# A change to a kernel

A Trainium2 kernel in raw Bass. Each change is traced through the code before it is run; then its result is given, and at the end why.

## The inputs

From the reference program:

~~~python
D_MODEL = 1024
BATCH = 1
SEQ = 512
DEPTH = 1
SSM_WIDTH = 512
SSM_GROUP = 16
SSM_GROUPS = SSM_WIDTH // SSM_GROUP
SSM_STATE = 64
DT_MIN = 0.001
DT_MAX = 0.1
N_HEADS = 8
N_KV_HEADS = 2
HEAD_DIM = 64
Q_PER_KV = N_HEADS // N_KV_HEADS
ATTN_WIDTH = N_HEADS * HEAD_DIM
KV_WIDTH = N_KV_HEADS * HEAD_DIM
WINDOW = 128
BLOCK = 128
SPLITS = (SSM_WIDTH,
          SSM_WIDTH + ATTN_WIDTH,
          SSM_WIDTH + ATTN_WIDTH + KV_WIDTH,
          SSM_WIDTH + ATTN_WIDTH + 2 * KV_WIDTH,
          SSM_WIDTH + ATTN_WIDTH + 2 * KV_WIDTH + D_MODEL)
IN_COLS = SSM_WIDTH + ATTN_WIDTH + 2 * KV_WIDTH + 2 * D_MODEL
N_GROUPS = 4
EXPERTS_PER_GROUP = 4
N_EXPERTS = N_GROUPS * EXPERTS_PER_GROUP
TOP_K = 2
D_EXPERT = 256
EPS = 1e-6
NEG = -1e30
kernel_name = "hybrid_s5_swa_sink_hmoe"
~~~

The reference program's inputs, by name, type and shape:

~~~text
x: float32 [1, 512, 1024]
norm_mix: float32 [1, 1024]
w_in: float32 [1, 1024, 3328]
ssm_lam_re: float32 [1, 32, 64]
ssm_lam_im: float32 [1, 32, 64]
ssm_log_dt: float32 [1, 32]
ssm_b_re: float32 [1, 32, 64, 16]
ssm_b_im: float32 [1, 32, 64, 16]
ssm_c_re: float32 [1, 32, 16, 64]
ssm_c_im: float32 [1, 32, 16, 64]
ssm_d: float32 [1, 512]
w_ssm_glu_val: float32 [1, 512, 1024]
w_ssm_glu_gate: float32 [1, 512, 1024]
q_norm: float32 [1, 64]
k_norm: float32 [1, 64]
attn_sinks: float32 [1, 8]
w_attn_up: float32 [1, 512, 1024]
w_out: float32 [1, 1024, 1024]
norm_ffn: float32 [1, 1024]
w_coarse: float32 [1, 1024, 4]
w_fine: float32 [1, 1024, 16]
w_expert_up: float32 [1, 16, 1024, 512]
w_expert_down: float32 [1, 16, 256, 1024]
~~~

## The kernel

This version passes the check below. Parts that the changes do not touch are left out, as marked.

~~~python
import math
from contextlib import ExitStack
import concourse.bass as bass
from concourse import mybir
F32 = mybir.dt.float32
F32R = mybir.dt.float32r
I32 = mybir.dt.int32
U32 = mybir.dt.uint32
ALU = mybir.AluOpType
ACT = mybir.ActivationFunctionType
AX_X = mybir.AxisListType.X
P = 128
# ... lines 13 to 19 left out
def hybrid_layer(nc, x, norm_mix, w_in, lam_re, lam_im, log_dt, b_re, b_im, c_re, c_im, d_skip,
# ... lines 21 to 24 left out
    TT = SEQ // P
# ... lines 26 to 39 left out
    NG = w_coarse.shape[2]
    NE = w_fine.shape[2]
    EPG = NE // NG
# ... lines 43 to 51 left out
    h2_rows = nc.dram_tensor("h2_rows", [SEQ, D], F32, kind="Internal").ap()
    out_rows = out[0]
    with ExitStack() as ctx:
        def sb(name, shape, dt=F32):
            return ctx.enter_context(nc.sbuf_tensor(name, shape, dt))
        def sem(name):
            return ctx.enter_context(nc.semaphore(name))
# ... lines 59 to 66 left out
        n_front = sum(sizes[name] for name in front)
        arenas = [sb("arena_front", [P, n_front]), sb("arena_back", [P, sum(sizes.values()) - n_front])]
# ... lines 69 to 72 left out
        def part(name, start, size, /, **dims):
            o = at[name] + start
            v = arenas[0][:, o:o + size] if name in front else arenas[1][:, o - n_front:o - n_front + size]
            if dims:
                v = v.rearrange("row (%s) -> row %s" % (" ".join(dims), " ".join(dims)),
                                **{k: d for k, d in list(dims.items())[1:]})
            return v
# ... lines 80 to 136 left out
        x2T = [part("rot", 512 * i, 512, k=4, n=P) for i in range(2)]
# ... lines 138 to 150 left out
        ident = sb("ident", [P, P])
        before = sb("before", [P, P], F32R)
        ones = sb("ones", [P, P], F32R)
        slot_no = sb("slot_no", [P, CAP])
        neg_dist = sb("neg_dist", [P, 2, 2 * P], F32R)
        dist_raw = part("rot", 0, 2 * P)
        slope_eye = rounded("slope_eye", "ga", SLOT - 4 * P, [P, 4, P])
        tok_id = sb("tok_id", [P, TT])
        par_i = sb("par_i", [P, 1], I32)
        par = sb("par", [P, 3])
        half_col = sb("half_col", [P, 16])
        halfpi = sb("halfpi", [P, 1])
        d_col = sb("d_col", [P, CT_])
        qg = sb("qg", [P, 3])
        sink = sb("sink", [P, HEADS])
        ssq = sb("ssq", [P, 3 * TT])
        gain_col = sb("gain_col", [P, DC])
        rstd = sb("rstd", [P, 2 * TT])
        qss = sb("qss", [P, 2 * TT, HEADS])
        qrs = sb("qrs", [P, 2 * TT, HEADS])
        ldt = sb("ldt", [ST, 2, 2])
        prm = sb("prm", [P, 7, ST])
        b_raw = spart("Sre", 0, 512, f=2, s=ST, h=GCH)
        c_raw = spart("Sim", 0, 512, f=2, c=CT_, p=STATE)
        c_exp = part("ga", 0, 1024, f=2, c=CT_, g=2, p=STATE)
        pw = sb("pw", [P, 2, SUB + 1, ST])
        pw_down = sb("pw_down", [P, 2, SUB - 1, ST])
        e1 = sb("e1", [P, 2, 3, ST])
        sc_t = sb("sc_t", [P, 6, ST])
        et = part("rot", 0, 4 * SPC * CH // 2, f=4, s=SPC, n=CH // 2)
# ... lines 181 to 186 stand in the diff
        lg = part("att", 400, GT * EPG, g=GT, e=EPG)
        below = part("att", 480, GT * EPG, g=GT, e=EPG)
        kept = part("att", 560, TT * NE, t=TT, e=NE)
        top = part("att", 624, GT)
        best_group = part("att", 644, TT * NG, t=TT, g=NG)
        both_sums = part("att", 660, 4 * TT, f=4, t=TT)
        chosen = rounded("chosen", "att", 704, [P, TT, NE])
        tg = rounded("tg", "att", 1024, [P, NE, TT, 4])
        pos = sb("pos", [P, NE, TT])
        flag_f = sb("flag_f", [P, 1])
        flag = sb("flag", [1, 1], I32)
        idx_all = sb("idx_all", [P, NE], U32)
        idx_half = sb("idx_half", [P, 2, NE - HALVED], U32)
        gate_all = sb("gate_all", [P, NE])
        idx = sb("idx", [P, 2], U32)
        gate = sb("gate", [P, 1])
# ... lines 203 to 206 left out
        sc = [bank("sc0"), bank("sc1")]
# ... lines 208 to 225 left out
        pj_free = [sem("pj_free0"), sem("pj_free1")]
        tp_free = [sem("tp_free0"), sem("tp_free1")]
        uT_done, u4_loaded = sem("uT_done"), sem("u4_loaded")
        qk_evac, qk_var, qk_rstd, qk_norm = sem("qk_evac"), sem("qk_var"), sem("qk_rstd"), sem("qk_norm")
        v_done, qT_done = sem("v_done"), sem("qT_done")
        gates_done = sem("gates_done")
        sc_full, m_ready, exp_done, p_done = (sem(n) for n in ("sc_full", "m_ready", "exp_done", "p_done"))
        slopes_done = sem("slopes_done")
        sum_ready = sem("sum_ready")
        pT_done, av_done = sem("pT_done"), sem("av_done")
        prm_act, prm_dve = sem("prm_act"), sem("prm_dve")
        rows_done, cexp_done, bbd_done = (sem(n) for n in ("rows_done", "cexp_done", "bbd_done"))
# ... lines 238 to 244 stand in the diff
        x2_done = sem("x2_done")
        n2_done, h2_scaled, h2T_done, lg_full = (sem(n) for n in ("n2_done", "h2_scaled", "h2T_done", "lg_full"))
        h2_stored = [sem(f"h2_stored{t}") for t in range(TT)]
        r_dve, r_act, r_pe = sem("r_dve"), sem("r_act"), sem("r_pe")
        route_done, flag_done = sem("route_done"), sem("flag_done")
        dve_chain, pool_chain = sem("dve_chain"), sem("pool_chain")
        pick_done, idx_full, idx_done = (sem(n) for n in ("pick_done", "idx_full", "idx_done"))
        gathered = [sem("gathered0"), sem("gathered1")]
        x2_stored, y_added = sem("x2_stored"), sem("y_added")
        half_added = [sem("half_added0"), sem("half_added1")]
        xt_full, xt_done, th_done, act_done = (sem(n) for n in ("xt_full", "xt_done", "th_done", "act_done"))
        up_high_done, up_low_done = sem("up_high_done"), sem("up_low_done")
# ... lines 257 to 282 left out
        def uses(order, key):
            n = order.index(key)
# ... lines 285 to 306 left out
        def piece_used(eng, n):
            if n == P_KV:
                eng.wait_ge(pj_full, pj_order.index(("qkv", TT - 1)) + 1)
            elif n < P_Q:
                eng.wait_ge(pj_full, pj_order.index(("u", 2 * (n - P_U) + 1)) + 1)
            elif n < P_G:
                eng.wait_ge(pj_full, pj_order.index(("qkv", 2 * TT - 1)) + 1)
            elif n < P_M:
                eng.wait_ge(pj_full, pj_order.index(("gate", 2 * (n - P_G) + 1)) + 1)
# ... lines 316 to 319 left out
        UNITS = [(hf, t) for hf in range(2) for t in range(TT)]
# ... lines 321 to 331 left out
        def piece_loads(n):
            return sum(16 * (3 if pieces[j][0] == "merge" else 1) for j in range(n % 2, n + 1, 2))
        def split_high(n):
# ... lines 335 to 337 left out
            elif P_Q <= n < P_G:
                nc.scalar.wait_ge(tp_full, tp_order.index(("ct", 1)) + 1)
            elif 2 <= n < P_OUT:
                piece_used(nc.scalar, n - 4 if P_G <= n < P_G + 2 else n - 2)
            z = piece_size(n)
            nc.scalar.activation(w_high[split_place(n)][:, 0:z], raw[n % 2][:, 0:z], ACT.Copy).then_inc(high_done, 1)
        def split_low(eng, n):
            eng.wait_ge(high_done, n + 1)
            z = piece_size(n)
            s = split_place(n)
            eng.tensor_tensor(w_low[s][:, 0:z], raw[n % 2][:, 0:z], w_high[s][:, 0:z].bitcast(F32), ALU.subtract
                              ).then_inc(low_done, 1)
        def all_added(eng):
            eng.wait_ge(y_added, 16 * HALVED)
            for h in range(2):
                eng.wait_ge(half_added[h], 16 * (NE - HALVED))
# ... lines 354 to 359 stand in the diff
            z = piece_size(n)
            pat = "p (%s) -> p %s" % (" ".join(dims), " ".join(dims))
            return [w[split_place(n)][:, 0:z].rearrange(pat, **dims) for w in (w_high, w_low)]
        def zy_parts(dst):
# ... lines 364 to 369 stand in the diff
            return part("att", (m % 2) * 1536, 1536, f=3, t=SEQ)
        def bc(v, shape):
            return v.broadcast_to(shape)
        def h_bank(t, f):
            return (tp, sc)[t % 2][f]
        def qk_part(buf, j, n):
            return buf[j % 2][:, n * (j // 2):n * (j // 2 + 1), :] if j < TT else buf[j % 2][:, 0:HEADS, :]
        block = ctx.enter_context(nc.Block())
        ctx.enter_context(nc.allow_non_contiguous_dma(reason="small parameters"))
        @block.sync
        def _(sp):
            def load_rows(t):
                sp.dma_start(x_in[:, t, :], x[0, t * P:(t + 1) * P, :]).then_inc(x_loaded[t], 16)
            def load_piece(n):
                kind, c0 = pieces[n]
# ... lines 385 to 387 left out
                if kind == "merge":
# ... lines 389 to 391 left out
                else:
                    w = w_in if kind == "in" else w_out
# ... lines 394 to 412 left out
            sp.dma_start(rw[:, :, 0:NG], w_coarse[0].rearrange("(k p) n -> p k n", p=P)).then_inc(small_loaded, 16)
            sp.dma_start(rw[:, :, NG:NG + NE], w_fine[0].rearrange("(k p) n -> p k n", p=P)).then_inc(small_loaded, 16)
# ... lines 415 to 476 left out
        def _(g):
            n_pool = [0]
            def link(ins):
                n_pool[0] += 1
                ins.then_inc(pool_chain, 1)
                g.wait_ge(pool_chain, n_pool[0])
# ... lines 483 to 485 left out
            link(g.memset(ident[:], 0.0))
            g.affine_select(out=ident[:], in_=ident[:], compare_op=ALU.not_equal, fill=1.0, base=0,
# ... lines 488 to 509 left out
            def rotations(c):
                first_rotations(c)
                double_rotations(1, CH // 2)
                g.sem_inc(e_done, 1)
            def first_rotations(c):
                s0 = slice(c * SPC, (c + 1) * SPC)
                if c:
                    g.wait_ge(S_done, c)
# ... lines 518 to 577 left out
            for e in range(NE):
# ... lines 579 to 584 left out
                elif e in LISTS:
                    g.wait_ge(idx_done, LISTS.index(e) + 1)
# ... lines 587 to 591 left out
            with g.If(over > 0):
                all_added(g)
                with g.Fori(0, MORE * NE) as b:
                    g.wait_ge(o_idx, b + 1)
                    g.sem_inc(gather_turn, 1)
# ... lines 597 to 599 left out
                    g.sem_inc(gather_turn, 1)
# ... lines 601 to 603 left out
        def _(act):
# ... lines 605 to 611 left out
            def turned_high(t):
                for f in range(2):
                    act.wait_ge(h_full, 2 * t + f + 1)
                    act.activation(h_high[:, 4 * f:4 * f + 4, t * P:(t + 1) * P], h_bank(t, f)[:].rearrange("p (k n) -> p k n", k=4),
                                   ACT.Copy).then_inc(h_high_done, 1)
            def qk_out(j):
# ... lines 618 to 623 left out
                if j < TT:
                    act.activation(v_tok[:, j, :], pj[b][:, KW:2 * KW], ACT.Copy).then_inc(v_done, 1)
                act.activation(qk_part(qk_raw, j, KVH), pj[b][:, 0:W], ACT.Copy).then_inc(pj_free[b], 1)
# ... lines 627 to 649 left out
            for c in range(CT_):
                n, b, _ = uses(pj_order, ("u", c))
                act.wait_ge(pj_full, n + 1)
                act.activation(uT[:, c].rearrange("p j n -> p n j"), pj[b][:].rearrange("p (n j) -> p n j", j=SUB),
                               ACT.Copy).then_inc(pj_free[b], 1)
                act.wait_ge(pj_free[b], uses(pj_order, ("u", c))[2] + 1)
                act.sem_inc(uT_done, 1)
# ... lines 657 to 664 left out
            act.activation(neg_dist[:, 1, :], neg_dist[:, 0, :].bitcast(F32), ACT.Copy, scale=2.0 ** (-8.0 * 2 / HEADS)
                           ).then_inc(slopes_done, 1)
            for kv in range(KVH):
                for b in range(2):
                    act.activation(slope_eye[:, 2 * kv + b, :], ident[:], ACT.Copy, scale=2.0 ** (-8.0 * (kv * QPK + b + 1) / HEADS)
                                   ).then_inc(slopes_done, 1)
            def high_zy(n, ready, count):
                act.wait_ge(ready, count)
                dst, src = zy_parts(h_high)[n]
                act.activation(dst, src, ACT.Copy).then_inc(zy_high, 1)
# ... lines 675 to 679 left out
            for i in range(2 * DC + 1):
                if i < 2 * DC:
# ... lines 682 to 688 left out
                    act.sem_inc(gates_done, 1)
                    if i == 2 * DC - 1:
                        high_zy(0, z_done, CT_ - 1)
                if i % 4 == 0 and i < 2 * DC:
                    c = i // 4
                    if c:
                        act.wait_ge(bu_full, c)
                    for f in range(2):
                        n, b, _ = uses(tp_order, ("w", c, f))
                        act.wait_ge(tp_full, n + 1)
                        act.activation(w1T[:, f], tp[b][:], ACT.Copy).then_inc(tp_free[b], 1)
                        act.wait_ge(tp_free[b], uses(tp_order, ("w", c, f))[2] + 1)
                        act.sem_inc(w1T_done, 1)
                if i % 4 == 2:
# ... lines 703 to 709 left out
                    for j in range(SUB):
                        ins = act.activation(toep[j * TCH:(j + 1) * TCH, :, j * TCH:], kps[:, :, 0:(SUB - j) * TCH], ACT.Copy)
                        ins.then_inc(toep_done if j < SUB - 1 else tp_free[b], 1)
                    act.wait_ge(tp_free[b], uses(tp_order, ("k", c))[2] + 1)
                    act.sem_inc(toep_done, 1)
                if i == 2 * DC:
                    gelu_parts(CT_ - 1)
                if i % 2 == 0 and i >= 2:
# ... lines 718 to 721 left out
                    act.activation(qT[:, 2 * kv:2 * kv + 2, blk * P:(blk + 1) * P],
                                   pj[b][:, 0:2 * P].rearrange("p (h q) -> p h q", h=2), ACT.Copy).then_inc(pj_free[b], 1)
                    act.wait_ge(pj_free[b], uses(pj_order, ("av", a))[2] + 1)
                    act.sem_inc(av_done, 1)
                    if a == NQ - 1:
                        high_zy(2, av_done, NQ)
                if i % 2 == 0 and i < 2 * DC:
# ... lines 729 to 733 left out
                    for h in range(QPK):
                        act.activation(probs[a % 2][:, h, 0:W], sc[h % 2][:, (h // 2) * 2 * P:(h // 2) * 2 * P + W], ACT.Exp,
# ... lines 736 to 738 left out
                if i % 2 == 0 and i < 2 * DC:
# ... lines 740 to 742 left out
                    for h in range(QPK):
                        act.activation(probs[a % 2][:, h, 0:W], probs[a % 2][:, h, 0:W], ACT.Copy,
# ... lines 745 to 747 left out
                if i % 4 == 3:
                    c = i // 4
                    act.wait_ge(y_full, c + 1)
                    act.activation(tb[0], mb[0][:], ACT.Copy).then_inc(y_evac, 1)
                if i % 2 == 1:
# ... lines 753 to 755 left out
                    for f in range(2 if a >= KVH else 1):
                        n, b, _ = uses(tp_order, ("pt", a, f))
                        act.wait_ge(tp_full, n + 1)
                        act.activation(pT[:, f], tp[b][:], ACT.Copy).then_inc(tp_free[b], 1)
                        act.wait_ge(tp_free[b], uses(tp_order, ("pt", a, f))[2] + 1)
                        act.sem_inc(pT_done, 1)
            high_zy(3, z_done, CT_)
            def merged_high(m):
                act.wait_ge(merged_done, m + 1)
                act.activation(m_high[:, m, :], merge_tmp(m)[:, 1, :], ACT.Copy).then_inc(m_high_done, 1)
            for m in range(DC):
                split_high(P_M + m + 1)
                if m:
                    merged_high(m - 1)
                if m == DC - 1:
                    split_high(P_OUT + 1)
                act.wait_ge(mg_full, 3 * m + 2)
                if m >= 2:
                    act.wait_ge(mg_free, m - 1)
                act.activation(merge_tmp(m)[:, 0, :], merge_banks(m)[0][:], ACT.Tanh, scale=0.25).then_inc(mg_act, 1)
# ... lines 776 to 781 stand in the diff
                    act.wait_ge(sq_done, TT + u - 1)
                act.activation(part("att", u % 2 * 512, 512), x2[:, t, hf * 512:(hf + 1) * 512], ACT.Square, scale=D ** -0.5,
# ... lines 784 to 789 stand in the diff
                act.wait_ge(rstd_done, TT + t + 1)
                act.activation(h2[t % 2], xg[t % 2], ACT.Copy, scale=rstd[:, TT + t:TT + t + 1]).then_inc(h2_scaled, 1)
# ... lines 792 to 797 stand in the diff
                if i >= 3:
                    act.wait_ge(half_used, i - 2)
                act.activation(up_high[i % 3][:], ring[i % NH], ACT.Copy).then_inc(up_high_done, 1)
            def high_rows(e):
                for f in range(2):
                    act.wait_ge(xt_full, e * 2 + (f + 1))
                    act.activation(xt_high[:, 4 * f:4 * f + 4, :], tp[f][:].rearrange("p (k n) -> p k n", k=4),
                                   ACT.Copy).then_inc(xt_high_done, 1)
            def turned_act(e):
                act.wait_ge(at_full, e + 1)
                act.activation(actT[e % 2][:, 1, :], sc[1][:, P:2 * P], ACT.Copy).then_inc(at_done, 1)
                act.activation(at_high[e % 2][:], sc[1][:, 0:P], ACT.Copy).then_inc(at_done, 1)
            def high_down(e):
# ... lines 811 to 813 left out
                act.activation(dn_high[e][:], down[e % 4][:, 0, :], ACT.Copy).then_inc(dn_high_done, 1)
            def rows_out(e):
# ... lines 816 to 821 left out
                for h in range(2):
# ... lines 823 to 825 left out
                    act.activation(y_out[b][:, h * 512:(h + 1) * 512], y_bank(e, h), ACT.Copy,
# ... lines 827 to 856 left out
            with act.If(over > 0):
                all_added(act)
                with act.Fori(0, MORE) as j:
                    with act.Fori(0, NE) as e:
# ... lines 861 to 863 left out
                        act.activation(actT[0], sc[1][:, 0:2 * P].rearrange("p (k n) -> p k n", k=2), ACT.Copy).then_inc(o_atd, 1)
                        act.wait_ge(o_dn, j * NE + e + 2)
                        for h in range(2):
                            act.activation(y_out[0][:, h * 512:(h + 1) * 512], mb[h][:], ACT.Copy,
# ... lines 868 to 870 left out
        def _(v):
# ... lines 872 to 877 left out
            def link(ins):
                mark(ins)
                settle()
# ... lines 881 to 887 left out
            def gained(hf, t):
                if hf == 0 and t == 0:
                    v.wait_ge(ffn_gain_loaded, 16)
                    for n in range(NP - 2, NP):
                        low_ready(v, n)
                if hf == 0 and t >= 2:
                    v.wait_ge(h2_scaled, t - 1)
                cols = slice(hf * 512, (hf + 1) * 512)
                v.wait_ge(x2_done, 2 * (TT * hf + t + 1))
                tt(xg[t % 2][:, cols], x2[:, t, cols], ffn_gain[:, cols], ALU.mult).then_inc(n2_done, 1)
            def variance2(t):
                v.wait_ge(sq_done, TT + TT + t + 1)
                stt(ssq[:, TT + t:TT + t + 1], ssq[:, TT + t:TT + t + 1], EPS, ssq[:, 2 * TT + t:2 * TT + t + 1], ALU.add, ALU.add
# ... lines 901 to 911 stand in the diff
            def row_piece(u, i):
                hf, t = UNITS[u]
                p_ = 2 * hf + i
                xs = x2[:, t, p_ * 256:(p_ + 1) * 256]
                v.wait_ge(pj_full, n_pj + 2 * u + (i + 1 if u in BY_PIECE else 2))
                stt(xs, out_bank(u, i), 0.5, xs, ALU.mult, ALU.add).then_inc(x2_done, 1)
            def mean_var(dst, n):
                ts(dst, dst, 1.0 / n, EPS, ALU.mult, ALU.add).then_inc(var_done, 1)
            def row_variance(t):
                v.wait_ge(sq_done, t + 1)
                mean_var(ssq[:, t:t + 1], D)
            def turned_low(t):
# ... lines 924 to 975 left out
            v.sem_inc(rows_done, 1)
# ... lines 977 to 986 left out
            v.sem_inc(cexp_done, 1)
            def qk_variance(j):
                H = KVH if j < TT else HEADS
                v.wait_ge(qk_evac, j + 1)
                link(v.tensor_reduce(qss[:, j, 0:H], qk_part(qk_sq, j, KVH), AX_X, ALU.add))
# ... lines 992 to 1018 left out
            v.sem_inc(rot_done, 1)
# ... lines 1020 to 1038 left out
            v.sem_inc(bbd_done, 1)
# ... lines 1040 to 1052 left out
            def qk_normalise(j):
# ... lines 1054 to 1064 left out
                v.sem_inc(qk_norm, 1)
            def qk_turned(j):
# ... lines 1067 to 1076 left out
                v.sem_inc(qT_done, 1)
            def input_weights(c):
# ... lines 1079 to 1087 left out
                v.sem_inc(w1_done, 1)
# ... lines 1089 to 1093 left out
            def output_weights(c):
# ... lines 1095 to 1111 left out
                v.sem_inc(cl_done, 1)
            def score_max(a):
# ... lines 1114 to 1117 left out
                for b in range(2):
                    mark(v.tensor_reduce(smx[:, a % 2, 0, b::2], sc[b][:].rearrange("p (h k) -> p h k", h=2)[:, :, 0:W],
                                         AX_X, ALU.max))
# ... lines 1121 to 1126 left out
                st = lambda i: smx[:, a % 2, i, :]
                v.wait_ge(exp_done, (QPK + 1) * (a + 1))
                link(tt(st(4), st(4), st(3), ALU.add))
                v.reciprocal(st(5), st(4)).then_inc(sum_ready, 1)
            def scan_tile(c):
                v.wait_ge(bu_full, c + 1)
                v.wait_ge(e_done, c + 1)
                if c:
                    v.wait_ge(z_done, c)
                X, Y = (mb[i][:].rearrange("p (q n) -> p q n", q=SPC) for i in range(2))
                mark(tt(tb[0], X, Ec, ALU.mult))
                mark(tt(tb[1], Y, Es, ALU.mult))
# ... lines 1139 to 1145 stand in the diff
                for q in range(SPC):
                    dec = bc(prm[:, 4, c * SPC + q:c * SPC + q + 1], [P, CH])
                    mark(v.tensor_tensor_scan(tb[1][:, q, :], dec, tb[0][:, q, :], 0.0, ALU.mult, ALU.add))
                    mark(v.tensor_tensor_scan(tb[3][:, q, :], dec, tb[2][:, q, :], 0.0, ALU.mult, ALU.add))
                settle()
                L = slice(0, CH - 1)
                wr, wi = tb[1][:, :, L], tb[3][:, :, L]
                if c:
                    v.wait_ge(y_full, c)
                mark(tt(tb[0][:, :, L], wr, Ec[:, :, L], ALU.mult))
                mark(tt(tb[2][:, :, L], wi, Es[:, :, L], ALU.mult))
                settle()
# ... lines 1158 to 1164 left out
                v.sem_inc(S_done, 1)
# ... lines 1166 to 1207 left out
            for i in range(2 * DC + 1):
# ... lines 1209 to 1222 left out
                    output_weights(i // 4 + 1)
                if i == 2 * DC - 1:
                    split_low(v, P_M)
                    v.wait_ge(pj_full, pj_order.index(("gate", i)) + 1)
                    v.wait_ge(av_done, NQ - KVH)
                    dst, src = zy_parts(h_high)[1]
                    mark(v.tensor_copy(dst, src))
                    low_zy(0)
            low_zy(3)
            def merged_low(m):
                v.wait_ge(m_high_done, m + 1)
                mark(tt(m_low[:, m, :], merge_tmp(m)[:, 1, :], m_high[:, m, :].bitcast(F32), ALU.subtract))
# ... lines 1235 to 1240 stand in the diff
                t3 = merge_tmp(m)
                split_low(v, P_M + m + 1)
                if m:
                    merged_low(m - 1)
                if m == DC - 1:
                    split_low(v, P_OUT + 1)
                v.wait_ge(mg_act, m + 1)
                v.wait_ge(mg_full, 3 * (m + 1))
                mark(stt(t3[:, 1, :], t3[:, 0, :], 1.0, V[:], ALU.add, ALU.mult))
                mark(stt(t3[:, 2, :], ta_gate[:, m, :], 1.0, A[:], ALU.add, ALU.mult))
                settle()
                v.sem_inc(mg_free, 1)
# ... lines 1253 to 1264 left out
            for u in range(2, 2 * TT - 1):
                hf, t = UNITS[u]
                if hf:
# ... lines 1268 to 1270 left out
                if hf:
                    gained(1, t)
                    variance2(t)
                turned2(u)
            gained(0, TT - 1)
            last = 2 * TT - 1
            row_piece(last, 0)
            turned2_piece(last, 0)
            row_piece(last, 1)
            gained(1, TT - 1)
            turned2_piece(last, 1)
            variance2(TT - 1)
            v.wait_ge(const_ready, 8)
# ... lines 1284 to 1290 stand in the diff
                end = (EPG + 1) * (EPG - 1 - d) + 1
                mark(tt(beats[:, :, EPG * d:EPG * d + end:EPG + 1], first, second, ALU.is_ge))
                mark(tt(beats[:, :, d:d + end:EPG + 1], second, first, ALU.is_gt))
            settle()
            link(v.tensor_reduce(rank.rearrange("p t g e -> p (t g e)"), beats.rearrange("p g (i j) -> p (g i) j", j=EPG), AX_X, ALU.add))
            link(ts(best_group, rank[:, :, 0, :], 0.0, None, ALU.is_equal))
            stt(chosen[:].rearrange("p t (g e) -> p t g e", g=NG), rank[:, :, 1:, :], 2.0,
                bc(best_group.rearrange("p t (g o) -> p t g o", o=1), [P, TT, NG, EPG]), ALU.is_lt, ALU.mult).then_inc(r_pe, 1)
            link(v.tensor_reduce(top, lg, AX_X, ALU.max))
            link(tt(below, lg, bc(top.rearrange("p (g o) -> p g o", o=1), [P, TT * (NG + 1), EPG]), ALU.subtract))
            v.wait_ge(rstd_done, 2 * TT)
            by_tile = below.rearrange("p (t g) e -> p t (g e)", t=TT)
# ... lines 1303 to 1309 stand in the diff
            def pick_list(e):
                if e >= 2:
                    v.wait_ge(idx_full, max(3, e))
                tt(pick[e % 2], bc(slot_no[:].rearrange("p (o n) -> p o n", o=1), [P, TT, CAP]),
                   bc(pos[:, e, :].rearrange("p (t o) -> p t o", o=1), [P, TT, CAP]), ALU.is_equal).then_inc(pick_done, 1)
            def read_lists(k):
                lo, hi = LISTS[k], LISTS[k + 1]
                v.wait_ge(idx_full, hi + 1)
                c0 = list_at(k)
                got = sc[0][:, c0:c0 + 4 * (hi - lo)].rearrange("p (e n) -> p e n", n=4)
                ts(idx_all[:, lo:hi], got[:, :, 0], float(SEQ), None, ALU.add)
                if lo >= HALVED:
                    for h in range(2):
                        ts(idx_half[:, h, lo - HALVED:hi - HALVED], got[:, :, 0], 2.0, float(2 * SEQ + h), ALU.mult, ALU.add)
                v.tensor_reduce(gate_all[:, lo:hi], got[:, :, 2:4], AX_X, ALU.add).then_inc(idx_done, 1)
# ... lines 1325 to 1330 left out
            for e in range(2):
                v.wait_ge(idx_full, e + 1)
                ts(idx_all[:, e:e + 1], sc[e][:, 128:129], float(SEQ), None, ALU.add).then_inc(first_idx, 1)
            v.wait_ge(r_act, 1)
            E4 = below.rearrange("p (t g) e -> p t g e", t=TT)
            mark(v.tensor_reduce(both_sums[:, 0, :], E4[:, :, 0, :], AX_X, ALU.add))
            link(tt(kept.rearrange("p t (g e) -> p t g e", g=NG), E4[:, :, 1:, :],
                    chosen[:].bitcast(F32).rearrange("p t (g e) -> p t g e", g=NG), ALU.mult))
            link(v.tensor_reduce(both_sums[:, 1, :], kept, AX_X, ALU.add))
            link(tt(both_sums[:, 2, :], both_sums[:, 0, :], both_sums[:, 1, :], ALU.mult))
            link(v.reciprocal(both_sums[:, 3, :], both_sums[:, 2, :]))
            link(tt(kept, kept, bc(both_sums[:, 3, :].rearrange("p (t o) -> p t o", o=1), [P, TT, NE]), ALU.mult))
            share = kept.rearrange("p t e -> p e t")
            link(v.tensor_copy(tg[:, :, :, 2], share))
            tt(tg[:, :, :, 3], share, tg[:, :, :, 2].bitcast(F32), ALU.subtract).then_inc(shares_done, 1)
            low_up(0, 0)
            for e in range(LISTS[1], LISTS[2]):
# ... lines 1348 to 1354 stand in the diff
                for f in range(2):
                    v.wait_ge(xt_high_done, e * 2 + (f + 1))
                    fs = (slice(None), slice(4 * f, 4 * f + 4), slice(None))
                    tt(xt_low[fs], tp[f][:].rearrange("p (k n) -> p k n", k=4), xt_high[fs].bitcast(F32),
                       ALU.subtract).then_inc(xt_done, 1)
            def swiglu(e):
                b = e % 2
                v.wait_ge(th_done, e + 1)
                stt(a1_e[b], th_e[b], 1.0, pj[b][:, 0:DE], ALU.add, ALU.mult).then_inc(act_done, 1)
                v.wait_ge(act_done, e * 2 + 1)
                stt(act_e[b], a1_e[b], 0.5, pj[b][:, DE:UP_N], ALU.mult, ALU.mult).then_inc(act_done, 1)
            def low_down(e):
                v.wait_ge(dn_high_done, e + 1)
                tt(dn_low[e % 4][:], down[e % 4][:, 0, :], dn_high[e][:].bitcast(F32), ALU.subtract).then_inc(dn_low_done, 1)
            def low_act(e):
                v.wait_ge(at_done, 2 * (e + 1))
                tt(at_low[e % 2][:], sc[1][:, 0:P], at_high[e % 2][:].bitcast(F32), ALU.subtract).then_inc(at_low_done, 1)
# ... lines 1372 to 1395 left out
            with v.If(over > 0):
                all_added(v)
                with v.Fori(0, MORE) as j:
                    ts(pos[:], pos[:], float(-CAP), None, ALU.add).then_inc(o_pos, 1)
                    v.wait_ge(o_pos, j + 1)
                    v.sem_inc(gather_turn, 1)
                    with v.Fori(0, NE) as e:
# ... lines 1403 to 1406 left out
                        ts(idx[:, 0:1], sc[0][:, 128:129], float(SEQ), None, ALU.add)
                        v.tensor_reduce(gate[:, 0:1], sc[0][:, 130:132], AX_X, ALU.add).then_inc(o_idx, 1)
# ... lines 1409 to 1418 left out
        def _(pe):
# ... lines 1420 to 1429 left out
            def turn_tile(t):
                for f in range(2):
# ... lines 1432 to 1434 left out
                    for k in range(4):
                        ins = pe.transpose(h_bank(t, f)[:, k * P:(k + 1) * P], xn[:, t, (4 * f + k) * P:(4 * f + k + 1) * P], ident[:])
# ... lines 1437 to 1468 left out
            for c in range(CT_):
# ... lines 1470 to 1476 left out
                if c == 0:
                    b = fill(tp_order, tp_free, ("prm",))
                    pe.wait_ge(rows_done, 1)
                    for i, src in enumerate((13, 14, 15, 16, 6, 8, 7)):
                        ins = pe.transpose(tp[b][:, i * ST:(i + 1) * ST], R(src), ident[0:ST, 0:ST])
                    ins.then_inc(tp_full, 1)
                if c == 1:
                    pe.wait_ge(cexp_done, 1)
                    for f in range(2):
                        b = fill(tp_order, tp_free, ("ct", f))
                        for g in range(CT_):
                            ins = pe.transpose(tp[b][:, g * P:(g + 1) * P], c_exp[:, f, g].rearrange("p g s -> p (g s)"), ident[:])
                        ins.then_inc(tp_full, 1)
            def turn_qk(j):
                pe.wait_ge(qk_norm, j + 1)
                b = fill(tp_order, tp_free, ("qkt", j))
                for k in range(KVH if j < TT else HEADS // 2):
                    ins = pe.transpose(tp[b][:, k * P:(k + 1) * P],
                                       qk_part(qk_nrm, j, 2 * KVH)[:, 2 * k:2 * k + 2, :].rearrange("p h d -> p (h d)"), ident[:])
# ... lines 1496 to 1507 left out
            def scores(a):
# ... lines 1509 to 1516 left out
                for b in range(2):
                    pe.matmul(sc[b][:].rearrange("p (h k) -> p h k", h=2)[:, :, 0:W], slope_eye[:, 2 * kv + b, :],
                              neg_dist[:, :, 2 * P - W:], start=True, stop=False, skip_group_check=True)
                for h in range(QPK):
                    hh = kv * QPK + h
                    ps = slice((hh % 2) * HD, (hh % 2) * HD + HD)
                    dst = sc[h % 2][:, (h // 2) * 2 * P:(h // 2) * 2 * P + W]
                    ins = pe.matmul(dst, qT[ps, hh // 2, t0:t0 + P], kT[ps, kv, t0 + P - W:t0 + P], start=False, stop=h >= 2,
                                    skip_group_check=True)
                ins.then_inc(sc_full, 1)
            def turn_probs(a):
                blk = a // KVH
                pe.wait_ge(p_done, QPK * (a + 1))
                for f in range(2 if blk else 1):
                    b = fill(tp_order, tp_free, ("pt", a, f))
                    for h in range(QPK):
                        ins = pe.transpose(tp[b][:, h * P:(h + 1) * P], probs[a % 2][:, h, f * P:(f + 1) * P], ident[:])
                    ins.then_inc(tp_full, 1)
            n_pt = [0]
            def values(a):
                blk, kv = a // KVH, a % KVH
                nf = 2 if blk else 1
                n_pt[0] += nf
                pe.wait_ge(pT_done, n_pt[0])
# ... lines 1541 to 1548 stand in the diff
                ins.then_inc(pj_full, 1)
            def turn_input_weights(c):
                pe.wait_ge(w1_done, c + 1)
                for f in range(2):
                    b = fill(tp_order, tp_free, ("w", c, f))
                    for q in range(SPC):
                        ins = pe.transpose(tp[b][:, q * P:(q + 1) * P], w1[:, f, q].rearrange("p i c -> p (i c)"), ident[:])
                    ins.then_inc(tp_full, 1)
            def own_inputs(c):
                pe.wait_ge(cl_done, c + 1)
                b = fill(tp_order, tp_free, ("k", c))
                for q in range(SPC):
# ... lines 1561 to 1565 left out
            def chunk_inputs(c):
# ... lines 1567 to 1574 left out
                ins.then_inc(bu_full, 1)
            def chunk_outputs(c):
                pe.wait_ge(S_done, c + 1)
                pe.wait_ge(toep_done, SUB * (c + 1))
                yb = mb[0][:].rearrange("p (j c) -> p j c", j=SUB)
                for q in range(SPC):
                    dst = yb[:, :, q * TCH:(q + 1) * TCH]
                    pe.matmul(dst, u4[:, c * SPC + q, :], toep[:, q, :], start=q == 0, stop=False, skip_group_check=True)
                for q in range(SPC):
                    dst = yb[:, :, q * TCH:(q + 1) * TCH]
                    pe.matmul(dst, Sre[:, q, :], CLre[:, q, 1:, :], start=False, stop=False, skip_group_check=True)
                    ins = pe.matmul(dst, Sim[:, q, :], CLim[:, q, 1:, :], start=False, stop=q == SPC - 1, skip_group_check=True)
                ins.then_inc(y_full, 1)
            def turn_outputs(c):
                pe.wait_ge(y_evac, c + 1)
                yt = tb[0].rearrange("p q n -> p (q n)")
                for j in range(SUB):
                    ins = pe.transpose(mb[1][:, j * P:(j + 1) * P], yt[:, j * P:(j + 1) * P], ident[:])
# ... lines 1593 to 1641 left out
                            first=not done).then_inc(mg_full, 1)
            m_hl = (m_high, m_low)
            def turn_rows2(u, i):
                hf, t = UNITS[u]
                pe.wait_ge(x2_done, 2 * u + i + 1)
                if u < 2:
                    pe.wait_ge(tp_free[u], (n_tp + 1 - u) // 2)
                else:
                    pe.wait_ge(h2T_done, 2 * u if u == BY_PIECE[1] and i else 2 * (u - 1))
                for k in range(2):
                    c0 = hf * 512 + (2 * i + k) * P
                    ins = pe.transpose(turned_bank(u, i)[:, k * P:(k + 1) * P], x2[:, t, c0:c0 + P], ident[:])
                ins.then_inc(tp_full, 1)
            def router(u):
                hf, t = UNITS[u]
# ... lines 1657 to 1665 stand in the diff
                tok = slice(t * P, (t + 1) * P)
                for k in ks:
                    if u == 0:
                        pe.wait_ge(m_low_done, k + 1)
                    ins = product(out_bank(u, i), [(both(m_hl, k, tok), both(w, k, slice(None)))], k == 0, k == DC - 1)
                return ins
            def out_pair(u, ks):
                hf, t = UNITS[u]
                tok = slice(t * P, (t + 1) * P)
                w2 = [x.rearrange("p s (k n) -> p s k n", k=DC) for x in out_halves[hf]]
                return product(pj[(u + 1) % 2][:].rearrange("p (s n) -> p s n", s=2),
                               [(both(m_hl, k, tok), both(w2, slice(None), k, slice(None))) for k in ks], ks[0] == 0, ks[-1] == DC - 1)
# ... lines 1678 to 1680 left out
            piece_ready(P_OUT + 1)
            pe.wait_ge(mg_free, DC)
            out_piece(0, 1, range(DC - 1))
            for i in range(2):
                out_piece(0, i, range(DC - 1, DC)).then_inc(pj_full, 1)
            for u in range(1, 2 * TT - 1):
                if u == TT:
                    piece_ready(P_OUT + 2)
                    piece_ready(P_OUT + 3)
                pe.wait_ge(x2_done, max(1, 2 * (u - 1)))
                out_pair(u, first_k)
                for i in range(2):
# ... lines 1693 to 1698 stand in the diff
            for i in range(2):
# ... lines 1700 to 1710 stand in the diff
            for t in range(TT):
                for later in range(t + 1, TT):
                    ins = pe.matmul(sc[0][:, later * NE:(later + 1) * NE], ones[:], chosen[:, t, :], start=False, stop=t == TT - 2)
            ins.then_inc(lg_full, 1)
            for t in range(TT):
                ins = pe.matmul(mb[0][:, 0:NE], ones[:], chosen[:, t, :], start=t == 0, stop=t == TT - 1)
            ins.then_inc(lg_full, 1)
            pe.wait_ge(route_done, 1)
            def place_index(e):
                pe.wait_ge(pick_done, e + 1)
                for t in range(TT):
                    ins = pe.matmul(sc[e][:, 128:130], pick[e][:, t, :], tg[:, e, t, 0:2], start=t == 0, stop=t == TT - 1)
                ins.then_inc(idx_full, 1)
            def place_shares():
                pe.wait_ge(shares_done, 1)
                for e in range(2):
                    for t in range(TT):
                        ins = pe.matmul(sc[0][:, 132 + 2 * e:134 + 2 * e], pick[e][:, t, :], tg[:, e, t, 2:4], start=t == 0, stop=t == TT - 1)
# ... lines 1729 to 1732 left out
            def place_list(e):
                k = sum(e >= lo for lo in LISTS[1:])
                c0 = list_at(k) + 4 * (e - LISTS[k])
                pe.wait_ge(pick_done, e + 1)
                for t in range(TT):
                    ins = pe.matmul(sc[0][:, c0:c0 + 4], pick[e % 2][:, t, :], tg[:, e, t, :], start=t == 0, stop=t == TT - 1)
# ... lines 1739 to 1741 left out
            def turn_rows(e):
                pe.wait_ge(gathered[e % 2], 16 * (e // 2 + 1))
                for f in range(2):
                    if e:
                        pe.wait_ge(xt_done, e * 2 + (f - 1))
                    for k in range(4):
                        ins = pe.transpose(tp[f][:, k * P:(k + 1) * P], row_chunk(xg[e % 2], 4 * f + k), ident[:])
# ... lines 1749 to 1765 left out
            def turn_act(e):
# ... lines 1767 to 1770 left out
                for k in range(2):
                    ins = pe.transpose(sc[1][:, k * P:(k + 1) * P], act_e[e % 2][:, k * P:(k + 1) * P], ident[:])
# ... lines 1773 to 1821 left out
            pe.sem_inc(o_dn, 1)
            pe.wait_ge(flag_done, 1)
            over = pe.value_load(flag[0:1, 0:1], min_val=0, max_val=1)
            with pe.If(over > 0):
                w = whole_up.rearrange("p (k n) -> p k n", k=DC)
                with pe.Fori(0, MORE) as j:
                    with pe.Fori(0, NE) as e:
                        b = j * NE + e
                        pe.wait_ge(o_pick, b + 1)
                        for t in range(TT):
                            ins = pe.matmul(sc[0][:, 128:132], pick[0][:, t, :],
# ... lines 1833 to 1835 left out
                        for k in range(DC):
                            ins = pe.transpose(tp[k // 4][:, (k % 4) * P:(k % 4 + 1) * P], row_chunk(xg[0], k), ident[:])
# ... lines 1838 to 1844 left out
                        for k in range(2):
                            ins = pe.transpose(sc[1][:, k * P:(k + 1) * P], act_e[0][:, k * P:(k + 1) * P], ident[:])
# ... lines 1847 to 1856 left out
def kernel(**inputs):
# ... lines 1858 to 1863 left out
    for name in _INS:
        a = _np.ascontiguousarray(inputs[name])
        arrays[f"in_{name}_dram"] = a
        args.append(nc.dram_tensor(f"in_{name}_dram", a.shape, _mybir.dt.from_np(a.dtype), kind="ExternalInput").ap())
    for i, (shape, dtype) in enumerate(_OUTS):
        dt = _mybir.dt.from_np(_np.dtype(dtype))
        args.append(nc.dram_tensor(f"out_{i}_dram", shape, dt, kind="ExternalOutput").ap())
# ... lines 1871 to 1874 left out
~~~

## The check

Each version is built for the chip and then run in the instruction-level simulator with its race detector on. The run must end, and the outputs must be finite and agree with the reference within bounds. A version can fail by a data race, a semaphore race, a deadlock, NaN or inf, wrong values, a read of memory that it has not written, or a refusal by the build. The simulator fills memory that was never written with NaN and refuses most reads of bytes that still belong to an earlier tile.

## Change 1, to the kernel above

~~~diff
--- before.py
+++ after.py
@@ -181,6 +181,8 @@
         weight_tmp = sb("weight_tmp", [P, SPC, SUB * TCH])
         smx = sb("smx", [P, 2, 6, QPK])
         rw = sb("rw", [P, DC, NG + NE])
+        four_eyes = sb("four_eyes", [P, NG + NE])
+        lgT = [part("v", 256 + P * i, P) for i in range(2)]
         GT = TT * (NG + 1)
         beats = part("att", 0, GT * EPG * EPG, g=GT, n=EPG * EPG)
         rank = part("att", 320, GT * EPG, t=TT, g=NG + 1, e=EPG)
@@ -238,7 +240,8 @@
         rot_done = sem("rot_done")
         e_done = sem("e_done")
         w1_done, w1T_done, cl_done, toep_done = (sem(n) for n in ("w1_done", "w1T_done", "cl_done", "toep_done"))
-        bu_full, bu_read, S_done = sem("bu_full"), sem("bu_read"), sem("S_done")
+        bu_full, S_done = sem("bu_full"), sem("S_done")
+        lg_turned = sem("lg_turned")
         y_full, y_evac, z_full, yv_done = (sem(n) for n in ("y_full", "y_evac", "z_full", "yv_done"))
         z_sq, z_arg, z_th, z_done = (sem(n) for n in ("z_sq", "z_arg", "z_th", "z_done"))
         mg_full, mg_act, mg_free, merged_done = (sem(n) for n in ("mg_full", "mg_act", "mg_free", "merged_done"))
@@ -354,6 +357,8 @@
         def y_bank(e, h):
             return (tp if e == NE - 1 else mb)[h][:]
         LAST_LISTS = len(LISTS) - 3
+        GROUP = P // 4
+        LOGITS = 3 * TT
         def list_at(k):
             return 192 + 8 * k
         def piece_w(n, /, **dims):
@@ -364,6 +369,12 @@
             early = slice(0, SEQ - P)
             return [(dst[:, 0:CT_ - 1, :], zT[:, 0:CT_ - 1, :]), (dst[:, CT_:, early], qT[:, :, early]),
                     (dst[:, CT_:, SEQ - P:], qT[:, :, SEQ - P:]), (dst[:, CT_ - 1, :], zT[:, CT_ - 1, :])]
+        lg_order = [("router", u) for u in range(TT + 1)]
+        for t in range(1, TT):
+            lg_order += [("router", TT + t), ("sum", t - 1)]
+        lg_order += [("sum", TT - 1)]
+        def logits_count(kind, n):
+            return lg_order.index((kind, n)) + 1
         def merge_banks(m):
             return [pj[0], sc[0], mb[0]] if m % 2 == 0 else [pj[1], sc[1], mb[1]]
         def merge_tmp(m):
@@ -776,6 +787,11 @@
             merged_high(DC - 1)
             for n in range(P_OUT + 2, NP):
                 split_high(n)
+            def turned_logits(t):
+                act.wait_ge(lg_full, logits_count("router", TT + t))
+                if t >= 2:
+                    act.wait_ge(lg_full, logits_count("sum", t - 2))
+                act.activation(lgT[t % 2], sc[1][:, t * P:(t + 1) * P], ACT.Copy).then_inc(lg_turned, 1)
             for u, (hf, t) in enumerate(UNITS):
                 act.wait_ge(x2_done, 2 * (u + 1))
                 if u >= 2:
@@ -784,6 +800,8 @@
                                accum_out=ssq[:, TT * (1 + hf) + t:TT * (1 + hf) + t + 1]).then_inc(sq_done, 1)
                 if hf == 0:
                     continue
+                if t:
+                    turned_logits(t - 1)
                 if t >= 2:
                     act.wait_ge(h2_stored[t - 2], 16)
                 act.wait_ge(n2_done, 2 * (t + 1))
@@ -792,6 +810,8 @@
                 act.wait_ge(h2_scaled, t + 1)
                 act.dma_start(h2_rows[t * P:(t + 1) * P, :], h2[t % 2]).then_inc(h2_stored[t], 16)
                 act.dma_start(out_rows[t * P:(t + 1) * P, :], x2[:, t, :]).then_inc(x2_stored, 16)
+                if t == TT - 1:
+                    turned_logits(t)
             def high_up(e, h):
                 i = 2 * e + h
                 act.wait_ge(ring_loaded[i % NH], 16 * (i // NH + 1))
@@ -901,11 +921,11 @@
                     ).then_inc(var_done, 1)
             def turned2(u):
                 if u >= 2:
-                    v.wait_ge(lg_full, u - 1)
+                    v.wait_ge(lg_full, logits_count("router", u - 2))
                 v.wait_ge(tp_full, n_tp + 2 * u + 2)
                 v.tensor_copy(x2T[u % 2], tp[u % 2][:].rearrange("p (k n) -> p k n", k=4)).then_inc(h2T_done, 2)
             def turned2_piece(u, i):
-                v.wait_ge(lg_full, u - 1)
+                v.wait_ge(lg_full, logits_count("router", u - 2))
                 v.wait_ge(tp_full, n_tp + 2 * u + i + 1)
                 v.tensor_copy(x2T[u % 2][:, 2 * i:2 * i + 2, :], turned_bank(u, i).rearrange("p (k n) -> p k n", k=2)
                               ).then_inc(h2T_done, 1)
@@ -1139,7 +1159,6 @@
                 mark(tt(tb[2], Y, Ec, ALU.mult))
                 mark(tt(tb[3], X, Es, ALU.mult))
                 settle()
-                v.sem_inc(bu_read, 1)
                 mark(tt(tb[0], tb[0], tb[1], ALU.add))
                 mark(tt(tb[2], tb[2], tb[3], ALU.subtract))
                 settle()
@@ -1235,6 +1254,7 @@
                 settle()
                 v.sem_inc(m_low_done, 1)
             link(tt(rw[:], rw[:], bc(gain_col[:].rearrange("p (k o) -> p k o", o=1), [P, DC, NG + NE]), ALU.mult))
+            link(v.tensor_reduce(four_eyes[:], ident[:].rearrange("p (k e) -> p e k", k=4)[:, 0:NG + NE, :], AX_X, ALU.add))
             v.wait_ge(gates_done, 2 * DC)
             for m in range(DC):
                 G, V, A = merge_banks(m)
@@ -1284,7 +1304,7 @@
             for n in range(2):
                 mark(v.tensor_copy(tg[:, :, :, n], bc(tok_id[:, :].rearrange("p (o t) -> p o t", o=1), [P, NE, TT])))
             mark(v.memset(beats[:, :, 0::EPG + 1], 0.0))
-            v.wait_ge(lg_full, 2 * TT)
+            v.wait_ge(lg_full, LOGITS)
             link(v.tensor_copy(lg, sc[0][:, 0:TT * (NG + NE)].rearrange("p (g e) -> p g e", e=EPG)))
             for d in range(1, EPG):
                 first, second = lg[:, :, 0:EPG - d], lg[:, :, d:EPG]
@@ -1303,7 +1323,7 @@
             tt(by_tile, by_tile, bc(rstd[:, TT:2 * TT].rearrange("p (t o) -> p t o", o=1), [P, TT, NG + NE]), ALU.mult
                ).then_inc(r_dve, 1)
             v.wait_ge(r_pe, 1)
-            v.wait_ge(lg_full, 2 * TT + 1)
+            v.wait_ge(lg_full, LOGITS + 1)
             stt(pos[:].rearrange("p e t -> p t e"), chosen[:].bitcast(F32), -AWAY, sc[0][:, 0:TT * NE].rearrange("p (t e) -> p t e", t=TT),
                 ALU.mult, ALU.add).then_inc(route_done, 1)
             v.wait_ge(route_done, 1)
@@ -1348,7 +1368,7 @@
                 pick_list(e)
             v.wait_ge(idx_full, 3)
             v.tensor_reduce(gate_all[:, 0:2], sc[0][:, 132:136].rearrange("p (e n) -> p e n", n=2), AX_X, ALU.add).then_inc(idx_done, 1)
-            v.wait_ge(lg_full, 2 * TT + 2)
+            v.wait_ge(lg_full, LOGITS + 2)
             link(v.tensor_reduce(flag_f[:], mb[0][:, 0:NE], AX_X, ALU.max))
             v.tensor_scalar(flag[0:1, 0:1], flag_f[0:1, 0:1], float(CAP), None, ALU.is_gt).then_inc(flag_done, 1)
             def low_rows(e):
@@ -1541,8 +1561,8 @@
                 pe.wait_ge(v_done, TT)
                 b = fill(pj_order, pj_free, ("av", a))
                 ph = pT.rearrange("p f (a b) q -> p f b a q", b=2)
-                for odd in range(2):
-                    for f in range(nf):
+                for f in range(nf):
+                    for odd in range(2):
                         ins = pe.matmul(pj[b][odd * HD:(odd + 1) * HD, 0:2 * P].rearrange("p (a q) -> p a q", a=2),
                                         v_tok[:, blk - nf + 1 + f, kv * HD:(kv + 1) * HD], ph[:, f, odd],
                                         start=f == 0, stop=f == nf - 1)
@@ -1657,9 +1677,13 @@
                 for k in range(4):
                     if k % 2 == 0:
                         pe.wait_ge(h2T_done, 2 * u + k // 2 + 1)
-                    ins = pe.matmul(sc[0][:, t * (NG + NE):(t + 1) * (NG + NE)], x2T[u % 2][:, k, :], rw[:, 4 * hf + k, :],
-                                    start=u == 0 and k == 0, stop=hf == 1 and k == 3, skip_group_check=True)
+                    ins = pe.matmul(sc[1][GROUP * k:GROUP * k + NG + NE, t * P:(t + 1) * P], rw[:, 4 * hf + k, :], x2T[u % 2][:, k, :],
+                                    start=u == 0, stop=hf == 1, skip_group_check=True)
                 ins.then_inc(lg_full, 1)
+            def sum_groups(t):
+                pe.wait_ge(lg_turned, t + 1)
+                pe.matmul(sc[0][:, t * (NG + NE):(t + 1) * (NG + NE)], lgT[t % 2], four_eyes[:], start=True, stop=True, skip_group_check=True
+                          ).then_inc(lg_full, 1)
             def out_piece(u, i, ks):
                 hf, t = UNITS[u]
                 w = piece_w(P_OUT + 2 * hf + i, k=DC, n=256)
@@ -1693,6 +1717,8 @@
                     turn_rows2(u - 1, i)
                 out_pair(u, last_k).then_inc(pj_full, 2)
                 router(u - 1)
+                if u > TT + 1:
+                    sum_groups(u - TT - 2)
             u = 2 * TT - 1
             pe.wait_ge(x2_done, 2 * (u - 1))
             out_piece(u, 0, first_k)
@@ -1700,11 +1726,14 @@
                 turn_rows2(u - 1, i)
             out_piece(u, 0, last_k).then_inc(pj_full, 1)
             router(u - 1)
+            sum_groups(TT - 3)
             out_piece(u, 1, first_k)
             turn_rows2(u, 0)
             out_piece(u, 1, last_k).then_inc(pj_full, 1)
             turn_rows2(u, 1)
             router(u)
+            for t in range(TT - 2, TT):
+                sum_groups(t)
             pe.wait_ge(r_pe, 1)
             pe.wait_ge(const_ready, 8)
             pe.matmul(sc[0][:, 0:TT * NE], before[:], chosen[:].rearrange("p t e -> p (t e)"), start=True, stop=False)
~~~

### Trace

**1. The hunks in order.**
- New SBUF `four_eyes` [128, 20] and `lgT`, two 128-column views of arena part "v" at offsets 256 and 384.
- Semaphore `bu_read` removed, `lg_turned` added.
- `GROUP = 32`, `LOGITS = 12`.
- `lg_order` and `logits_count` give the new numbering of `lg_full`.
- ScalarE `turned_logits(t)` copies `sc[1]` columns t·128 onward into `lgT[t % 2]`, called inside the `UNITS` loop.
- VectorE `turned2` and `turned2_piece` wait on the new numbers.
- `v.sem_inc(bu_read, 1)` removed.
- VectorE builds `four_eyes` from `ident`.
- Three later `lg_full` waits rebased to `LOGITS`.
- `values`: the `f` and `odd` loops swapped, writing `pj[b]`.
- `router` swaps operands and writes `sc[1]` by quadrant; `sum_groups` writes `sc[0]`.
- Four `sum_groups` call sites on TensorE.

**2. Numbering of `lg_full`.** TT = 4, NG + NE = 20. `lg_order` gives routers 0 to 4 the values 1 to 5, then router 5 = 6, sum 0 = 7, router 6 = 8, sum 1 = 9, router 7 = 10, sum 2 = 11, sum 3 = 12.
TensorE's loop runs u = 1 to 6 and issues `router(u - 1)`, routers 0 to 5. Only u = 6 meets `u > TT + 1`, giving `sum_groups(0)`. After the loop come router 6, `sum_groups(1)`, router 7, sums 2 and 3. The program order matches the list, and 12 equals `LOGITS`. The Trainium skill, page "PSUM — Partial Sum Buffer", states that matmuls start and complete in program order, so each count names one matmul.

**3. Can the new waits form a cycle?** ScalarE at u = 5 runs `turned_logits(0)` and needs `lg_full` 5, router 4, issued in TensorE's trip u = 5. Router 4 needs `h2T_done` 10 from `turned2(4)`, which follows `variance2(0)`, which needs ScalarE's square of u = 4, already issued. `sum_groups(0)` needs `lg_turned` 1 from that copy. At u = 6 ScalarE needs 6, at u = 7 it needs 8 and 7, at the end 10 and 9. Router 7 needs `turned2_piece(7, 1)`, which waits for 6 and for `tp_full`. ScalarE's last call stands after `wait_ge(rstd_done, TT + t + 1)`; the increment of `rstd_done` is left out. `variance2(3)` needs the square of u = 7, issued before `turned_logits(2)`. The printed waits all point backwards in these orders.

**4. Values of the router.** With u = 0 each k writes partitions 32k to 32k+19 with `start=True`, which clears the bits of bank `sc[1]` on its own quadrant only. Units 1 to 3 find clear bits on columns 128 onward and overwrite. Units 4 to 7 accumulate the second half of the model dimension. `four_eyes[p, e]` is the sum over k of `ident[p, 32k + e]`, which is 1 where p mod 32 = e, so the sum matmul adds the four partials. It writes 20 columns of `sc[0]` with `start=True`, which clears bits and keeps the earlier tiles' data. `four_eyes` is written under `link` before the merge loop, and TensorE's `wait_ge(mg_free, DC)` follows it.

**5. Rows nobody's router writes.** `turned_logits` reads all 128 partitions of `sc[1]`, while the router writes 20 of each 32. Is partition 20 to 31 unwritten? `scores` and the odd merge trips (`merge_banks` gives `sc[1]` as V, read whole as `V[:]`) filled the bank earlier with finite values. These rows meet zeros of `four_eyes` and add nothing.

**6. Does the copy out of `sc[1]` overlap router writes into the same bank?** `turned_logits(0)` waits for `lg_full` 5 and reads columns 0 to 127 on all four quadrants. Router 5 writes columns 128 to 255 of the same bank, on all four quadrants. Its printed waits are `pe.wait_ge(h2T_done, 2 * u + k // 2 + 1)` only, 11 and 12, from `turned2(5)`.
Is `turned2(5)` behind the copy? It follows `variance2(1)`, which needs `sq_done` 10, the square of u = 5. ScalarE issues that square before `turned_logits(0)`, so it says nothing about the copy. `turned2(5)` waits for `lg_full` 4 and `tp_full`, both from TensorE. `gained(1, t)` waits on `x2_done` only; its `h2_scaled` wait is for hf = 0. The first TensorE wait on `lg_turned` is in `sum_groups(0)`, after router 5. So the read of `turned_logits(0)` and the writes of router 5 have no order between them.

**7. The later trips.** `turned_logits(1)` (columns 128 to 255, after 6) against router 6 (columns 256 to 383): `turned2(6)` follows `variance2(2)`, whose square precedes the copy on ScalarE, and `sum_groups(1)` comes after router 6. `turned_logits(2)` against router 7 has the same shape: `gained(0, 3)` waits for `h2_scaled` 2, which comes from t = 1 and covers only `turned_logits(0)`. The bytes are disjoint in all three pairs. The same PSUM page states that two engines on one bank and quadrant collide even on disjoint columns, and that guards belong to the bank and quadrant, not the address. Three unordered ScalarE-read and TensorE-write pairs on `sc[1]` follow. The old router left `sc[0]` unread until all eight units had finished.

**8. Reuse of `lgT` and `sc[0]`.** `turned_logits(2)` overwrites `lgT[0]` after `lg_full` 7, sum 0; `turned_logits(3)` waits for 9, sum 1. Both slots are guarded. VectorE reads `sc[0]` after 12. The definition of part "v" and of `turned_bank` and `out_bank` are left out, so the size of "v", its other tenants and any use of `sc[1]` by those banks cannot be settled from the printed lines. The first router write into `sc[1]` follows `mg_free` reaching DC, after the last read of V.

**9. The swap in `values`.** The order becomes (f 0, odd 0, start), (f 0, odd 1, start), then both f = 1 matmuls. The two groups write partitions 0 to 63 and 64 to 127, different quadrants, so neither start clears the other's bits. `pj_full` still rides on the last matmul.

**10. `bu_read` and operands.** No printed line waits on `bu_read`, and the diff removes no wait, so it had no waiter. The router's outputs start at partitions 0, 32, 64 and 96, the column-tile positions that the Trainium skill, page "TensorE: Matmul & The Clock Gate", allows; both inputs span 128 partitions. `lgT` and `four_eyes` are plain fp32 in SBUF.

**11. Weighing.** Counts, values and slot reuse hold. The fault shown by the printed lines is the missing order between ScalarE's reads of `sc[1]` and the following router writes into that bank, first met between `turned_logits(0)` and router 5. The doubt is that the columns are disjoint and the overlap in time depends on the schedule. The forecast is a PSUM bank conflict reported as a data race.

Verdict before the run: it fails with a data race (chance of passing: 40 in 100).

### Result

The version failed with a data race.

~~~text
PsumBankConflict: PSUM bank conflict (core 0): PE WRITE(sc1) and the earlier Activation READ(sc1) both use PSUM bank 5, partitions 0-31, and nothing orders them: the earlier instruction is Activation instruction #250 and engine PE is only synchronized with Activation instructions through #249.
Prior Instruction I-1579 : ACT Activation wait:S[lg_full]>=5 out=[dt.float32@arena_back_set+17664:[[29952, 128], [1, 128]]] in=[dt.float32@sc1_set:[[512, 128], [1, 128]], 0, 1, 0] func=ActivationFunctionType.Copy  update:S[lg_turned]++1
Current Instruction I-5217 :  PE Matmult wait:S[h2T_done]>=11 out=[dt.float32@sc1_set+128:[[512, 20], [1, 128]]] in=[dt.float32@arena_back_set+19456:[[29952, 128], [1, 128]], dt.float32@rw_set+80:[[160, 128], [1, 20]]] start_tensor_calc=False stop_tensor_calc=True tile_size=(128, 32) tile_position=(0, 0) 
~~~

## Trying a fix

Step 6 found it: Activation's wait on `lg_full` 5 marks `turned_logits(0)`, reading `sc1`; PE's wait on `h2T_done` 11 marks router 5, writing column 128, partitions 0 to 31. Step 7 names the other pairs. Each router from 5 must wait for `lg_turned` at `u - TT`.

~~~diff
--- before.py
+++ after.py
@@ -1674,4 +1674,6 @@
                 ins.then_inc(tp_full, 1)
             def router(u):
+                if u > TT:
+                    pe.wait_ge(lg_turned, u - TT)
                 hf, t = UNITS[u]
                 for k in range(4):
~~~

Routers 5, 6 and 7 now wait for copies 1, 2 and 3, which need only routers 4, 5 and 6 and, for the third, sum 0. The squares ahead of those copies need output units whose products TensorE has already issued, so no cycle appears. `turned_logits(3)` follows router 7, and the last sum waits for it. A left-out user of `sc[1]` or of part "v", hidden until now, is the remaining risk, and a small one. Chance of passing: 88 in 100.

The patched version passed the check.

The pass confirms that the three waits order copies 0 to 2 of `sc[1]` (the try's copies 1, 2 and 3) before the next router's writes and bring no deadlock; the patched version was not run on a chip. It cures the fault and gives up the overlap of copies 0 to 2 with routers 5 to 7. "Need only routers 4, 5 and 6" is false: copies 0 to 2 also stand behind ScalarE's `act.wait_ge(n2_done, 2 * (t + 1))` and `act.wait_ge(rstd_done, TT + t + 1)` of the trip before. "Writing column 128, partitions 0 to 31" is loose: the matmul in the message writes columns 128 to 255 on partitions 0 to 19, and 0 to 31 is the quadrant in conflict.

## Why change 1 failed

The rule that decides the case stands in the message and in the Trainium skill, page "PSUM — Partial Sum Buffer": two engines on one bank and quadrant need an order even on disjoint columns. That page reports error status 1004 and wrong reads from such collisions on trn2, so a chip is at risk whenever the two overlap in time (not run). Before the change the router's bank was read only after `lg_full` had reached `2 * TT`.

The trace in hindsight. Steps 6 and 7 decided it, and both hold. Step 1 miscounts: the diff adds three `sum_groups` call sites on TensorE, which make four calls; this has no bearing on the result. The result settles the doubt of step 11: disjoint columns do not excuse the pair, and the check reports missing order, whatever the timing. The message names only the first pair; the wait in the patched version also covers the later pairs of step 7. Steps 3 and 8 rested on left-out lines (`rstd_done`, part "v", `turned_bank`, `out_bank`); the patched version keeps `lgT` and those banks as they are, and it passed.

To carry over. When a change starts evacuating finished columns of a PSUM bank while later matmuls still write other columns of that bank on the same quadrants, check that each such matmul is ordered against the copy: either the copy waits for the matmul, or the matmul waits for the semaphore of the copy or of something that is ordered after the copy. A wait on an instruction issued before the copy gives no such order.
